# A change to a kernel

A Trainium2 kernel in raw Bass. Each change is traced through the code before it is run; then its result is given, and at the end why.

## The inputs

From the reference program:

~~~python
D_MODEL = 1024
BATCH = 1
SEQ = 512
DEPTH = 1
CHUNK = 64
Q_BLOCK = 128
POOL_WIDTH = D_MODEL // 2
POOL_WINDOWS = (2, 4, 8, 16)
N_POOL_GROUPS = len(POOL_WINDOWS)
POOL_GROUP = POOL_WIDTH // N_POOL_GROUPS
SB_HEAD_DIM = 64
SB_HEADS = (D_MODEL // 2) // SB_HEAD_DIM
SB_WIDTH = SB_HEADS * SB_HEAD_DIM
IN_WIDTH = POOL_WIDTH + 3 * SB_WIDTH
N_BRANCHES = 2
D_FF = 4 * D_MODEL
RMS_EPS = 1e-6
DEPTH_2 = 2
N_META = 16
N_A_LAYERS = DEPTH_2 // 2
N_B_LAYERS = DEPTH_2 - N_A_LAYERS
NORM_EPS = 1e-6
GDN_QK_HEADS = 8
GDN_V_HEADS = 16
GDN_DK = 128
GDN_DV = 128
GDN_CONV = 4
GDN_CHUNK = 64
GDN_QK_W = GDN_QK_HEADS * GDN_DK
GDN_V_W = GDN_V_HEADS * GDN_DV
GDN_CONV_W = 2 * GDN_QK_W + GDN_V_W
GDN_IN_W = GDN_CONV_W + GDN_V_W + 2 * GDN_V_HEADS
MLA_HEADS = 16
MLA_NOPE = 128
MLA_ROPE = 64
MLA_V = 128
MLA_Q_RANK = 256
MLA_KV_RANK = 128
MLA_QK = MLA_NOPE + MLA_ROPE
MLA_V_W = MLA_HEADS * MLA_V
MLA_IN_W = MLA_Q_RANK + MLA_V_W
ROPE_THETA = 10000.0
def setup_inputs(seed=0):
    out = dict(first_inputs(seed))
    for name, value in second_inputs(seed + 1).items():
        if name != "x":
            out[name + "_2"] = value
    return out
def setup_inputs(seed=0):
    import zlib
    import numpy as np
    out = dict(_drawn_inputs(seed))
    spreads = {}
    factors = {'pool_scale': 3.732,
     'b_gate': 8.0,
     'g_post_mix': 3.021,
     'g_pre_mlp': 3.278,
     'g_post_mlp': 3.426,
     'pre_norm_2': 2.696,
     'post_norm_2': 3.822,
     'gdn_out_norm_2': 5.064,
     'kv_norm_2': 5.725,
     'kv_latent_norm_2': 5.904,
     'mla_q_latent_norm_2': 8.0}
    for name, (base, spread) in spreads.items():
        noise = np.random.default_rng([zlib.crc32(name.encode()), seed]).standard_normal(out[name].shape)
        drawn = base * np.exp(spread * noise) if base else spread * noise
        out[name] = __import__('jax').numpy.asarray(drawn.astype(out[name].dtype))
    for name, factor in factors.items():
        out[name] = (out[name] * factor).astype(out[name].dtype)
    return out
~~~

## The kernel

This version passes the check below. Parts that the changes do not touch are left out, as marked.

~~~python
import concourse.bass as bass
import numpy as np
from concourse import mybir
from contextlib import ExitStack
F32 = mybir.dt.float32
FR = mybir.dt.float32r
BF16 = mybir.dt.bfloat16
ALU = mybir.AluOpType
ACT = mybir.ActivationFunctionType
AX = mybir.AxisListType
P = 128
D = 1024
KT = D // P
SEQ, META = 512, 16
T = META + SEQ
HALF = T // 2
PW = KT * P
RING = 4
AHEAD = 2
NG = 4
HG = 4
UNITS = tuple((2 * p + a, i) for p in range(2) for a, i in
              ((0, 0), (1, 2), (0, 1), (1, 3), (1, 0), (0, 2), (1, 1), (0, 3)))
CHUNKS = 5
LATER = CHUNKS - 1
# ... lines 26 to 33 left out
P_KV = P_GDN + 64
P_MLA = P_KV + 4
# ... lines 36 to 47 left out
BLK = 16
# ... lines 49 to 59 left out
ROTATED = tuple((slice(32 * (q ^ 1), 32 * (q ^ 1) + 32), slice(32 * q, 32 * q + 32)) for q in range(4))
# ... lines 61 to 73 left out
def tokens(c):
    return (0, META) if c == 0 else (META + P * (c - 1), P)
def two(ap):
    return ap.rearrange("p (a b) -> p a b", a=2)
def build(nc, A, out):
    ctx = ExitStack()
    with ctx:
# ... lines 81 to 83 left out
        wsp = sb("wsp", RING * 2 * PW, FR)[:].rearrange("p (s h n) -> p s h n", s=RING, h=2)
        with nc.sbuf_tensor("y_late", [P, KT * T], FR) as late:
# ... lines 86 to 91 left out
        mats_all = sb("mats", (NMAT + 1) * P)
        mats = mats_all[:, 0:NMAT * P].rearrange("p (m n) -> p m n", m=NMAT)
        def level_mask(l, n):
            at = mats[0:n, META_LEVELS, BLK * l:BLK * (l + 1)] if n == META else \
# ... lines 96 to 100 left out
        with nc.sbuf_tensor("decay_r", [P, 2 * T], FR) as decay_t:
            GR = decay_t[:, 0:2 * SEQ].rearrange("p (b n) -> p b n", b=2)
        rope_all = sb("rope", 2 * T)
        rope = rope_all[:].rearrange("p (a t) -> p a t", a=2)
        small = sb("small", 768)
        with nc.sbuf_tensor("wp_s", [P, 1024], FR) as wpt:
            wp_s = wpt[:].rearrange("p (h n) -> p h n", h=2)
        qs_f = sb("qs_f", 1024)
        with nc.sbuf_tensor("wba_s", [P, 2 * 256 + 96], FR) as wba_all:
            pass
        wba_f = sb("wba_f", 2 * 256 + 96)
        wba_s = wba_all[:, 0:512].rearrange("p (h k n) -> p h k n", h=2, k=KT)
        ones_r = sb("ones_r", 2 * P, FR)[:].rearrange("p (m n) -> p m n", m=2)
        mats_b = sb("mats_b", 3 * P, BF16)[:].rearrange("p (m n) -> p m n", m=3)
        HS = sb("h_split", 2 * KT * T, FR)[:].rearrange("p (h k t) -> p h k t", h=2, k=KT)
        sm_all = sb("sm", 6 * CHUNKS * (16 + HG))
        sm = sm_all[:, 0:6 * CHUNKS * 16].rearrange("p (a c n) -> p a c n", a=6, c=CHUNKS)
        smg = sm_all[:, 6 * CHUNKS * 16:].rearrange("p (a c n) -> p a c n", a=6, c=CHUNKS)
        gate_rs = sm_all[:, 0:SEQ]
# ... lines 120 to 125 stand in the diff
        OV = sb("ov", 2 * KT * T)
        with nc.sbuf_tensor("aux", [P, 3200], FR) as AUX:
            pass
        AX2 = sb("aux_f", 3200)
# ... lines 130 to 132 left out
        PS = ctx.enter_context(nc.psum_tensor("ps", [P, 8, 512], F32))
        def acc2(b):
            return PS[:, b:b + 2, 0:HALF]
# ... lines 136 to 138 left out
        N1 = norm_scratch(F, 6208, SEQ)
        N2 = norm_scratch(OV, 0, T)
        N2r = norm_scratch(OV, 0, SEQ)
        NK = norm_scratch(F, 4224, T)
# ... lines 143 to 186 left out
        S = quad(OV, 7680)
        CL = (quad(F, 8448), quad(AX2, 2560), quad(OV, 7680))
# ... lines 189 to 191 left out
        lane_wt = row_wt = F[:, 9040:9296]
        lane_tmp = F[:, 8976:9040]
# ... lines 194 to 201 left out
            return mats[:, m, :].rearrange("p (b j) -> p b j", j=BLK).unsqueeze(1)\
                .to_broadcast([P, HG, P // BLK, BLK])
        VB, KD, R, VN, QD, SQO, RO = (quad(OV, 512 * i) for i in range(7))
# ... lines 205 to 212 stand in the diff
        qlat = tuple(v[:, 0:SEQ] for v in NK["tmp"])
        qsq = tuple(v[:, 0:SEQ] for v in NK["sq"])
        qrs = NK["sum"][:, 0:SEQ]
        ckv = AUX[:, 0:2 * T].rearrange("p (h t) -> p h t", h=2)
        cq = AUX[:, 2 * T:2 * T + 4 * SEQ].rearrange("p (h k t) -> p h k t", h=2, k=2)
# ... lines 218 to 224 left out
        rq = (OV[:, 528:1040], OV[:, 1040:1552])
        VT = OV[:, 1552:4112].rearrange("p (c n) -> p c n", c=CHUNKS)
        YM = yt[:, 4112:8208].rearrange("p (h k t) -> p h k t", h=2, k=4)
        mz = (qs_f[:, 0:SEQ], qs_f[:, SEQ:2 * SEQ], spare[:, 1280:1792], spare[:, 128:640])
# ... lines 229 to 236 left out
        def sem(name):
            if name not in sems:
                sems[name] = ctx.enter_context(nc.semaphore(name))
            return sems[name]
        landed = [sem(f"landed{i}") for i in range(RING)]
        hi_ready = sem("hi_ready")
        lo_ready = sem("lo_ready")
        used = sem("panel_used")
# ... lines 245 to 248 left out
        def turn(p, i, length):
            return p if i is None else p + i * length
        def split_high(act, p, i=None, length=0):
            s = p % RING
            rounds = 16 * (p // RING + 1)
            act.wait_ge(landed[s], rounds if i is None else rounds + i * (16 * length // RING))
            if p >= RING:
                act.wait_ge(used, turn(p - RING + 1, i, length))
            act.activation(wsp[:, s, 0, :], raw[:, s, :], ACT.Copy).then_inc(hi_ready, 1)
        def split_low(pool, p, i=None, length=0):
            s = p % RING
            pool.wait_ge(hi_ready, turn(p + 1, i, length))
            pool.tensor_tensor(wsp[:, s, 1, :], raw[:, s, :], wsp[:, s, 0, :].bitcast(F32),
                               ALU.subtract).then_inc(lo_ready, 1)
        def mm3(pe, o, wh, wl, xh, xl, start, stop):
            pe.matmul(o, wh, xh, start=start, stop=False)
            pe.matmul(o, wh, xl, start=False, stop=False)
            return pe.matmul(o, wl, xh, start=False, stop=stop)
# ... lines 267 to 275 left out
        def tile_512(pe, p, b, x, i=None, length=0, x_ready=None, signal=True):
            pe.wait_ge(lo_ready, turn(p + 1, i, length))
# ... lines 278 to 282 left out
            last.then_inc(used, 1)
        def tile_T(pe, p, b, x, i=None, length=0, x_ready=None):
            pe.wait_ge(lo_ready, turn(p + 1, i, length))
# ... lines 286 to 289 left out
            last.then_inc(used, 1)
# ... lines 291 to 310 left out
        def added(tag, k):
            if k in POOL_ADDS:
                return sem("norm_added_pool"), nth("norm_added_pool", tag, POOL_ADDS.index(k) + 1)
# ... lines 314 to 318 left out
        def norm_square(act, tag, src, N, kt, ready=None):
# ... lines 320 to 327 left out
        def norm_sum_step(dve, tag, N, kt):
# ... lines 329 to 331 left out
            dve.tensor_tensor(N["sum"], N["sq"][0] if kt == 1 else N["sum"], N["sq"][kt % 2],
                              ALU.add).then_inc(sem("norm_sum"), 1)
# ... lines 334 to 356 left out
        def norm_rsqrt(act, tag, N, wide, b=4, to=None):
# ... lines 358 to 365 left out
            act.activation(N["rs"] if to is None else to, N["rs"], ACT.Exp, scale=-0.5).then_inc(sem("norm_rs"), 1)
# ... lines 367 to 380 left out
        def norm_high(act, tag, N, at):
            for kt in range(KT):
                act.wait_ge(sem("norm_scaled"), nth("norm_scaled", tag, kt + 1))
                act.activation(at(0, kt), N["tmp"][kt % 2], ACT.Copy).then_inc(sem("norm_hi"), 1)
# ... lines 385 to 397 left out
        def gained_high(act, tag, kt, dst, src, gain, ready=None):
            if ready is not None:
                act.wait_ge(*ready)
            act.activation(dst, src, ACT.Copy, scale=col(gain, kt)).then_inc(sem("norm_hi"), 1)
        def gained_low(dve, tag, kt, dst, src, gain, hi):
            dve.wait_ge(sem("norm_hi"), nth("norm_hi", tag, kt + 1))
            dve.scalar_tensor_tensor(out=dst, in0=src, scalar=col(gain, kt), in1=hi.bitcast(F32),
                                     op0=ALU.mult, op1=ALU.subtract).then_inc(sem("norm_lo"), 1)
        def norm_add_odd(pool, tag, N, c):
            for kt in POOL_ADDS:
                pool.wait_ge(sem("norm_branch"), nth("norm_branch", tag, kt + 1))
                pool.tensor_tensor(X[:, kt, c], X[:, kt, c], N["tmp"][1], ALU.add)\
                    .then_inc(sem("norm_added_pool"), 1)
        REAL, ALL = slice(META, T), slice(0, T)
        def hs(c):
            return lambda part, kt: HS[:, part, kt, c]
# ... lines 414 to 421 left out
        def gdn_groups(group):
            for g in range(NG):
                group(g, g == 0)
# ... lines 425 to 430 stand in the diff
            group(0, True)
            with engine.Fori(1, NG) as g:
                group(g, False)
# ... lines 434 to 436 left out
        def sigmoid(act, count, buf, out_ap):
# ... lines 438 to 440 left out
            act.activation(out_ap, buf, ACT.Exp, scale=-1.0).then_inc(sem("sigmoid"), 1)
# ... lines 442 to 448 left out
        def gst(i, n, k):
            return i * n + k
# ... lines 451 to 467 left out
        def tail_done(h, k):
            if k in POOL_ADDS:
                return sem("norm_added_pool"), nth("norm_added_pool", "nD", len(POOL_ADDS) * h + POOL_ADDS.index(k) + 1)
            return sem("norm_added"), nth("norm_added", "nD", len(DVE_ADDS) * h + DVE_ADDS.index(k) + 1)
# ... lines 472 to 490 left out
        def mix_added(h, k):
            if k in POOL_ADDS:
                return sem("norm_added_pool"), nth("norm_added_pool", "nA", len(POOL_ADDS) * h + POOL_ADDS.index(k) + 1)
            return sem("norm_added"), nth("norm_added", "nA", len(DVE_ADDS) * h + DVE_ADDS.index(k) + 1)
# ... lines 495 to 500 left out
        def _(sp):
            for q in range(4):
                sp.dma_start(X[:, 2 * q:2 * q + 2, META:T], A["x"][:, 2 * q:2 * q + 2, :]).then_inc(sem(f"x_in{q}"), 16)
            sp.dma_start(cols[:, :], A["cols"]).then_inc(sem("consts_in"), 16)
            sp.dma_start(mats[:, 0:NEG_TRIL_16, :], A["mats"][:, 0:NEG_TRIL_16, :]).then_inc(sem("consts_in"), 16)
# ... lines 506 to 509 left out
            sp.dma_start(X[:, :, 0:META], A["meta"]).then_inc(sem("late_in"), 16)
# ... lines 511 to 514 left out
            def refill(p, i=None, length=0):
                sp.wait_ge(lo_ready, turn(p + 1, i, length))
                src = A["w"][p + RING] if i is None else \
                    A["w"][bass.ds(i * length + (p + RING), 1)].rearrange("a p n -> p (a n)")
                sp.dma_start(raw[:, p % RING, :], src).then_inc(landed[p % RING], 16)
# ... lines 520 to 522 left out
            def gdn_group(g, first):
                def weights(j):
                    refill(turn(*gdn_panel(j, g)))
                def m_out(c):
                    sp.wait_ge(sem("g_m1"), gst(g, CHUNKS, ORDER.index(c) + 1))
# ... lines 528 to 583 left out
        def _(pool):
# ... lines 585 to 608 left out
            def gdn_group(g, first):
                def low(j):
                    p, i, length = gdn_panel(j, g)
# ... lines 612 to 655 left out
                    pool.wait_ge(sem("z_lo"), gst(g, 4, 0))
# ... lines 657 to 681 left out
            def mla_group(g, first):
                for j in range(MLA_FIRST if first else 12):
                    p, i, length = mla_panel(j, g)
# ... lines 685 to 694 left out
        def _(act):
# ... lines 696 to 912 left out
            def gdn_group(g, first):
                def split_ahead(j):
                    p, i, length = gdn_panel(j, g)
# ... lines 916 to 938 left out
                def decays(c):
# ... lines 940 to 944 left out
                    for h in range(HG):
                        act.activation(e[:, h, :], PS[0:n, DECAY_BANK[c], h * P:h * P + n], ACT.Abs,
                                       scale=1.0 if c else -1.0,
# ... lines 948 to 1039 left out
                def norm_o(c):
                    n = tokens(c)[1]
                    at = gst(g, CHUNKS, c + 1)
# ... lines 1043 to 1049 left out
                def exp_z(t):
# ... lines 1051 to 1053 left out
                    act.activation(zsig, zrow[t], ACT.Exp, scale=-1.0).then_inc(sem("sig_exp"), 1)
                def sigmoid_z(t):
                    sigmoid(act, nth_z(g, t), zsig, zsig)
                def high_y(t):
                    act.wait_ge(sem("z_y0"), gst(g, 4, t + 1))
                    act.wait_ge(sem("z_y"), gst(g, 4, t + 1))
                    act.activation(YX[:, 0, t, :], zrow[t], ACT.Copy).then_inc(sem("z_hi"), 1)
                for c in range(CHUNKS):
                    n = tokens(c)[1]
                    at = gst(g, CHUNKS, c + 1)
                    if c:
                        act.wait_ge(sem("g_gr2"), gst(g, LATER, c))
                        if c > 1:
                            act.wait_ge(sem("g_o"), at - 1)
                        act.activation(QD[:, :, 0:n], bank(2, n), ACT.Exp, scale=-1.0).then_inc(sem("g_eg"), 1)
                        norm_o(c - 1)
                    act.wait_ge(sem("g_vn"), at)
                    if c:
                        act.wait_ge(sem("g_o"), at - 1)
                    act.activation(VN[0:n, :, :], PS[0:n, 3, :].rearrange("p (h n) -> p h n", h=HG),
                                   ACT.Copy).then_inc(sem("g_vns"), 1)
# ... lines 1075 to 1078 left out
                    act.wait_ge(sem("g_o"), at)
# ... lines 1080 to 1085 left out
                else:
                    p, i, length = gdn_panel(15, g)
                    act.wait_ge(used, turn(p + 1, i, length))
# ... lines 1089 to 1099 left out
            act.wait_ge(used, P_KV)
# ... lines 1101 to 1106 left out
            act.dma_start(rope, A["rope"]).then_inc(sem("rows_moved"), 16)
# ... lines 1108 to 1119 left out
            act.activation(two(rt[0]), acc2(0), ACT.Ln, bias=col("eps")).then_inc(sem("lat_act"), 1)
            act.wait_ge(sem("lat_act"), 2)
            act.activation(rt[0], rt[0], ACT.Exp, scale=-0.5).then_inc(sem("lat_act"), 1)
# ... lines 1123 to 1125 left out
            act.activation(ckv[:, 0, :], rt[1], ACT.Copy).then_inc(sem("lat_act"), 1)
            act.activation(gate_rs, NK["rs"][:, META:T], ACT.Copy).then_inc(sem("lat_act"), 1)
# ... lines 1128 to 1133 left out
            act.activation(qrs, qrs, ACT.Exp, scale=-0.5).then_inc(sem("lat_act"), 1)
            for t in range(2):
                act.wait_ge(sem("lat_dve"), 10 + 2 * t)
                act.activation(cq[:, 0, t, :], qlat[t], ACT.Copy).then_inc(sem("lat_act"), 1)
            SCALE = float(192 ** -0.5)
            def mla_group(g, first):
                last_panel = MLA_FIRST if first else 12
                def split_ahead(j):
                    if j < last_panel:
                        p, i, length = mla_panel(j, g)
                        split_high(act, p + AHEAD, i, length)
                def exp_z(t):
                    act.wait_ge(sem("z_copy"), gst(g, 4, 16 + t + 1))
                    if t:
# ... lines 1148 to 1157 stand in the diff
                        act.activation(YM[:, 0, t, :], mz[t], ACT.Copy).then_inc(sem("z_hi"), 1)
                split_ahead(2)
# ... lines 1160 to 1167 stand in the diff
                    if u < 16:
                        b, i = u % 2, UNITS[u][1]
                        act.wait_ge(sem("m_nmx"), gst(g, 16, u + 1))
                        if u >= 2:
                            act.wait_ge(sem("m_pt"), gst(g, 16, u - 1))
                        if i < 3:
                            s_ap = PS[:, 4 + 2 * b, 0:META + P * (i + 1)]
                            p_ap = PR[b][:, 0:META + P * (i + 1)]
                        else:
                            s_ap, p_ap = acc2(4 + 2 * b), two(PR[b])
                        act.activation(p_ap, s_ap, ACT.Exp, bias=tiny[:, b:b + 1],
                                       accum_out=tiny[:, 2 + b:3 + b]).then_inc(sem("m_p"), 1)
                    if 1 <= u <= 16 and u % 2 == 0:
# ... lines 1181 to 1183 left out
                            act.wait_ge(sem("m_o"), gst(g, 16, v - 1))
                        act.activation(PT[1][0:META, 0, :], PS[0:META, 3, 0:P], ACT.Copy)\
                           .then_inc(sem("m_pt0"), 1)
                    if u >= 2:
# ... lines 1188 to 1194 stand in the diff
                    if u in (3, 5, 7, 9):
                        sigmoid(act, nth_mz(g, (u - 3) // 2), mzsig, mzsig)
                    if u >= 2 and u % 2 == 0:
                        split_ahead(4 + u // 2)
            mla_loop(act, mla_group)
            act.wait_ge(sem("z_y"), 32)
            for t in range(4):
                act.activation(YM[:, 0, t, :], mz[t], ACT.Copy).then_inc(sem("z_hi"), 1)
# ... lines 1203 to 1210 left out
            def tail_rsqrt(h):
# ... lines 1212 to 1215 left out
                act.activation(tail_rs(h), N2r["rs"][:, r], ACT.Exp, scale=-0.5).then_inc(sem("norm_rs"), 1)
# ... lines 1217 to 1224 left out
        def _(dve):
# ... lines 1226 to 1245 left out
            dve.tensor_tensor(wba_s[:, 1, :, :], wba_raw.rearrange("p (k n) -> p k n", k=KT),
                              wba_s[:, 0, :, :].bitcast(F32), ALU.subtract).then_inc(sem("wp_lo"), 1)
# ... lines 1248 to 1250 left out
            def pool_front(g):
# ... lines 1252 to 1266 left out
                dve.scalar_tensor_tensor(out=r, in0=src[:, PADC:], scalar=1.0 / w, in1=pa[:, PADC:],
                                         op0=ALU.mult, op1=ALU.subtract).then_inc(sem("pool_a"), 1)
# ... lines 1269 to 1461 left out
            def gdn_group(g, first):
                def tile_used(j):
                    p, i, length = gdn_panel(j, g)
# ... lines 1465 to 1497 left out
                def gram(b, c):
                    if c == 0:
                        return PS[0:META, b, 0:2 * P].rearrange("p (h n) -> p h n", h=2)[:, :, 0:META]
                    at = 2 * P * ((c - 1) % 2)
# ... lines 1502 to 1659 left out
                    dve.wait_ge(sem("z_hi"), gst(g, 4, t + 1))
                    dve.tensor_tensor(YX[:, 1, t, :], zrow[t], YX[:, 0, t, :].bitcast(F32), ALU.subtract)\
                       .then_inc(sem("z_lo"), 1)
# ... lines 1663 to 1673 left out
                for c in range(CHUNKS):
                    o, n = tokens(c)
                    at, later = gst(g, CHUNKS, c + 1), gst(g, LATER, c)
# ... lines 1677 to 1715 left out
                    if c < LATER:
                        dve.wait_ge(sem("g_su"), gst(g, LATER, c + 1))
                        if c:
                            dve.wait_ge(sem("g_s1"), gst(g, LATER - 1, c))
                            dve.tensor_tensor(S, SD, bank(5, P, P), ALU.add).then_inc(sem("g_s"), 1)
# ... lines 1721 to 1737 left out
            for m in range(8):
                if m % 2:
                    dve.wait_ge(used, P_KV - 4 + m // 2 + 1)
# ... lines 1741 to 1752 left out
            for k in range(KT):
# ... lines 1754 to 1758 left out
                if k in DVE_ADDS:
                    dve.wait_ge(sem("x_in1" if k > 1 else "x_in0"), 32)
                    dve.wait_ge(sem("norm_branch"), nth("norm_branch", "nC", k + 1))
                    dve.tensor_tensor(X[:, k, :], X[:, k, :], NK["tmp"][k % 2], ALU.add).then_inc(sem("norm_added"), 1)
# ... lines 1763 to 1770 left out
            dve.wait_ge(used, P_KV + 2)
            dve.wait_ge(sem("norm_rs"), nth("norm_rs", "n4", 1))
            dve.tensor_tensor(two(rt[1]), acc2(0), two(NK["rs"]), ALU.mult).then_inc(sem("lat_dve"), 1)
# ... lines 1774 to 1776 left out
            dve.tensor_tensor(two(rk[0]), acc2(2), two(rope[:, 0, :]), ALU.mult).then_inc(sem("lat_dve"), 1)
# ... lines 1778 to 1781 left out
            dve.tensor_tensor(rk[0], rk[0], rk[1], ALU.add).then_inc(sem("lat_dve"), 1)
            dve.wait_ge(sem("lat_dve"), 4)
            dve.tensor_tensor(krope, rk[0], NK["rs"], ALU.mult).then_inc(sem("lat_dve"), 1)
            def scaled_latent(t):
                dve.wait_ge(used, P_KV + 2 + t + 1)
                dve.tensor_tensor(qlat[t], PS[:, 6 + t, :], NK["rs"][:, META:T], ALU.mult).then_inc(sem("lat_dve"), 1)
# ... lines 1788 to 1795 left out
            for t in range(2):
# ... lines 1797 to 1800 left out
                dve.tensor_tensor(cq[:, 1, t, :], qlat[t], cq[:, 0, t, :].bitcast(F32), ALU.subtract)\
                   .then_inc(sem("lat_dve"), 1)
            dve.wait_ge(sem("acc_zero"), 3)
            def low_y(t, count):
                dve.wait_ge(sem("z_hi"), count)
                dve.tensor_tensor(YM[:, 1, t, :], mz[t], YM[:, 0, t, :].bitcast(F32), ALU.subtract)\
                   .then_inc(sem("z_lo"), 1)
            def mla_group(g, first):
                def panel_used(j):
# ... lines 1810 to 1833 stand in the diff
                def silu_z(t):
                    dve.wait_ge(sem("z_copy"), gst(g, 4, 16 + t + 1))
                    dve.wait_ge(sem("sigmoid"), nth_mz(g, t))
                    dve.tensor_tensor(mz[t], mz[t], mzsig, ALU.mult).then_inc(sem("z_silu"), 1)
# ... lines 1838 to 1844 stand in the diff
                    else:
                        dve.wait_ge(sem("out_half"), gst(g, 4, 4 + 4 * NG + m // 2 + 1 - 4))
                    dve.wait_ge(sem("m_add"), gst(g, 8, m + 1 - 8))
                    dve.tensor_tensor(accT[:, m, REAL], accT[:, m, REAL], PS[:, FILL[m % 2], :], ALU.add)\
                       .then_inc(sem("m_add"), 1)
                for u in range(17):
                    if u < 16:
                        b, i, at = u % 2, UNITS[u][1], gst(g, 16, u + 1)
                        dve.wait_ge(sem("m_s"), at)
                        s_ap = PS[:, 4 + 2 * b, 0:META + P * (i + 1)] if i < 3 else acc2(4 + 2 * b)
                        dve.tensor_reduce(tiny[:, 4 + b:5 + b], s_ap, AX.X if i < 3 else AX.XY, ALU.max)\
                           .then_inc(sem("m_mx"), 1)
                        dve.wait_ge(sem("m_mx"), at)
                        dve.tensor_scalar(tiny[:, b:b + 1], tiny[:, 4 + b:5 + b], -1.0, None, ALU.mult)\
# ... lines 1859 to 1867 stand in the diff
                        silu_z(u // 2 - 2)
                    if u >= 9 and not first:
                        add_out(u - 9)
                    if u < 16:
                        dve.wait_ge(sem("m_p"), at)
                        dve.reciprocal(tiny[:, 6 + b:7 + b], tiny[:, 2 + b:3 + b]).then_inc(sem("m_rd"), 1)
                        dve.wait_ge(sem("m_rd"), at)
                        w = META + P * (i + 1)
# ... lines 1876 to 1895 left out
            def tail_add(h, m):
# ... lines 1897 to 1900 left out
                dve.tensor_tensor(accT[:, m, c], accT[:, m, c], tail_bank(h, m), ALU.add).then_inc(sem("m_add"), 1)
            def tail_sum_step(h, k):
# ... lines 1903 to 1907 left out
                dve.tensor_tensor(total, N2r["sq"][0][:, r] if k == 1 else total, N2r["sq"][k % 2][:, r],
                                  ALU.add).then_inc(sem("norm_sum"), 1)
            def tail_norm(h, k):
# ... lines 1911 to 1918 left out
                if k in DVE_ADDS:
                    dve.wait_ge(*tail_branch(h, k))
                    dve.tensor_tensor(X[:, k, c], X[:, k, c], tmp, ALU.add).then_inc(sem("norm_added"), 1)
# ... lines 1922 to 1937 left out
        def _(pe):
# ... lines 1939 to 1951 left out
            for kt in range(KT):
                pe.wait_ge(*split_ready("n1", kt + 1))
                for m in range(2):
                    last = mm3(pe, PS[:, m, :], *panel(P_U + m, kt), HS[:, 0, kt, REAL], HS[:, 1, kt, REAL],
                               kt == 0, kt == KT - 1)
                    if kt == KT - 1:
                        last.then_inc(used, 1)
# ... lines 1959 to 2164 left out
            def gdn_group(g, first):
                def ready(j):
                    p, i, length = gdn_panel(j, g)
                    pe.wait_ge(lo_ready, turn(p + 1, i, length))
                def part(j, kt):
                    return panel(gdn_panel(j, g)[0], kt)
# ... lines 2171 to 2193 left out
                def grams(b, c, t):
                    o, n = tokens(c)
                    for q in range(2):
                        if c == 0:
                            dst = PS[0:n, 4, (t + q) * P:(t + q) * P + n]
                        else:
                            at = (2 * ((c - 1) % 2) + q) * P
# ... lines 2201 to 2423 left out
                def norm_o(c):
                    n = tokens(c)[1]
                    at = gst(g, CHUNKS, c + 1)
# ... lines 2427 to 2444 left out
                            pe.wait_ge(sem("z_lo"), gst(g, 4, kt + 1 - 4))
# ... lines 2446 to 2448 left out
                for c in range(CHUNKS):
                    o, n = tokens(c)
                    at, later = gst(g, CHUNKS, c + 1), gst(g, LATER, c)
# ... lines 2452 to 2473 left out
                    else:
                        gate_half(3, 0)
                        pe.wait_ge(sem("g_vb"), at)
# ... lines 2477 to 2487 left out
                    if c:
                        pe.wait_ge(sem("g_qd"), later)
                        pe.wait_ge(sem("g_store"), at - 1)
# ... lines 2491 to 2493 left out
                    pe.wait_ge(sem("g_vns"), at)
# ... lines 2495 to 2513 left out
            for t in range(4):
                pe.wait_ge(lo_ready, P_KV - 4 + t + 1)
                for half in range(2):
# ... lines 2517 to 2519 left out
                    for kt in range(4):
                        if m == 0:
                            pe.wait_ge(sem("z_lo"), 4 * NG - 4 + kt + 1)
                        last = mm3t(pe, 2 * half, *panel(P_KV - 4 + t, 4 * half + kt), YX, kt, kt == 0, kt == 3)
                    last.then_inc(used if half else sem("out_half"), 1)
# ... lines 2525 to 2527 left out
            for kt in range(KT):
                pe.wait_ge(*split_ready("n4", kt + 1))
                for t in range(2):
                    last = mm3t(pe, 2 * t, *panel(P_KV + t, kt), Y, kt, kt == 0, kt == KT - 1)
                    if kt == KT - 1:
                        last.then_inc(used, 1)
# ... lines 2534 to 2552 left out
            def mla_group(g, first):
                def panel_split(j):
                    p, i, length = mla_panel(j, g)
                    pe.wait_ge(lo_ready, turn(p + 1, i, length))
                def part(j, kt):
                    return panel(mla_panel(j, g)[0], kt)
                def fill_z(t, half):
                    if half == 0:
                        panel_split(3 + t)
                        if t >= 2:
                            pe.wait_ge(sem("z_copy"), gst(g, 4, 16 + t - 1))
                    for kt in range(4 * half, 4 * half + 4):
                        last = mm3(pe, PS[:, FILL[t % 2], :], *part(3 + t, kt), HS[:, 0, kt, REAL], HS[:, 1, kt, REAL],
                                   kt == 0, kt == KT - 1)
                    if half:
                        last.then_inc(used, 1)
                def fill_out(m):
                    if m % 2 == 0:
                        panel_split(7 + m // 2)
                    if m < 2:
                        pe.wait_ge(sem("z_copy"), gst(g, 4, 16 + 3 + m))
# ... lines 2574 to 2581 stand in the diff
                def fill(k):
                    if k < 8:
                        fill_z(k // 2, k % 2)
                    elif not first:
                        fill_out(k - 8)
                panel_split(0)
# ... lines 2588 to 2627 stand in the diff
                        [(4 + 2 * b, 0, HALF), (5 + 2 * b, HALF, T)]
                def nope_scores(u):
# ... lines 2630 to 2638 stand in the diff
                    for bank_, lo_, hi_ in key_parts(u):
                        pe.matmul(PS[:, bank_, 0:hi_ - lo_], QR[r, h // 2, P * i:P * i + P], krope[r, lo_:hi_],
                                  start=False, stop=True)
                def mask_scores(u):
                    bank_, lo_, hi_ = key_parts(u)[-1]
# ... lines 2644 to 2649 stand in the diff
                            each(u + 1)
                    if 1 <= u < 16:
                        fill(u)
                    if 1 <= u <= 16:
# ... lines 2654 to 2659 left out
                        for c in range(i + 2):
                            o, n = tokens(c)
# ... lines 2662 to 2680 left out
                pe.matmul(PS[:, 7, 0:2], part(j, 0)[0], cq[:, 0, 0, 0:2],
                          start=True, stop=True).then_inc(used, 1)
            mla_loop(pe, mla_group)
            def tail_tile(h, m):
# ... lines 2685 to 2692 left out
                for kt in range(4):
                    if h == 0 and m == 0:
                        pe.wait_ge(sem("z_lo"), 28 + kt + 1)
# ... lines 2696 to 2712 left out
def host_layout(inp):
# ... lines 2714 to 2721 left out
    def packed(w):
        t = tiles(w)
        per = KT // t.shape[2]
        t = t.reshape(t.shape[0] // per, per, P, t.shape[2], P).transpose(0, 2, 1, 3, 4)
        return t.reshape(-1, P, PW)
# ... lines 2727 to 2739 left out
    for g in range(NG):
        for a, n in ((1024 + 256 * g, 256), (256 * g, 256), (2048 + 512 * g, 512), (4096 + 512 * g, 512)):
            out.append(whole(gin[:, a:a + n]))
        if g:
            out.append(packed(gout[512 * (g - 1):512 * g]))
    out.append(packed(gout[512 * (NG - 1):]))
    down = f["kv_w_down_2"]
    x1, x2 = down[:, 128:160], down[:, 160:192]
    out.append(whole(np.concatenate([down[:, 0:128], x1, x2, x1, x2], axis=1)))
    win = f["mla_w_in_2"][0]
    out.append(whole(win[:, 0:256]))
    up = f["kv_w_up_2"].reshape(128, 16, 2, 128)
    qup = f["mla_w_q_up_2"][0].reshape(256, 16, 192)
    wo = f["mla_w_out_2"][0]
    def mla_out(g):
# ... lines 2755 to 2764 stand in the diff
        out.append(np.zeros((1, P, PW), np.float32))
    out.append(mla_out(NG - 1))
    w = np.concatenate(out, axis=0)
    assert w.shape[0] == STREAM
    def column(v):
        return v.reshape(-1, P).T
    inv = (1.0 / np.arange(1, 17)).astype(np.float32)
    vec = [column(f["g_pre_mix"]), column(f["pool_scale"]), column(f["b_gate"]), column(f["g_post_mix"]),
# ... lines 2773 to 2775 left out
           column(f["gdn_out_norm_2"][0]), np.full((P, 1), 1e-6, np.float32), np.tile(inv, (P, 1))]
    conv = f["gdn_conv_w_2"][0].T.reshape(32, P, 4)
    order = [t for g in range(NG) for t in (8 + 2 * g, 9 + 2 * g, 2 * g, 2 * g + 1,
                                            16 + 4 * g, 17 + 4 * g, 18 + 4 * g, 19 + 4 * g)]
    conv = conv[order].transpose(1, 0, 2).reshape(P, NG * 32)
# ... lines 2781 to 2783 left out
    mats = [a == b, a <= b, -1.0 * (a >= b), -one, one, np.where(a >= b, -1e30, 0.0),
            np.where(b > a, -1e30, 0.0), one / 1024, one / 128, one / 256]
# ... lines 2786 to 2789 left out
    mats = np.stack([np.asarray(m, np.float32) for m in mats], axis=1)
# ... lines 2791 to 2793 left out
    rope = np.stack([np.tile(cos, (4, 1)), np.tile(np.concatenate([sin, -sin]), (2, 1))], axis=1)
# ... lines 2795 to 2813 left out
~~~

## The check

Each version is built for the chip and then run in the instruction-level simulator with its race detector on. The run must end, and the outputs must be finite and agree with the reference within bounds. A version can fail by a data race, a semaphore race, a deadlock, NaN or inf, wrong values, a read of memory that it has not written, or a refusal by the build. The simulator fills memory that was never written with NaN and refuses most reads of bytes that still belong to an earlier tile.

## Change 1, to the kernel above

~~~diff
--- before.py
+++ after.py
@@ -120,6 +120,8 @@
         cwg = sb("cwg", 32)
         negb = sb("negb", 16)
         tiny = sb("tiny", 16)
+        with nc.sbuf_tensor("work_r", [P, 9408], FR) as work_r:
+            pass
         F = sb("work", 9408)
         with nc.sbuf_tensor("y_split", [P, 2 * KT * T], FR) as yt:
             Y = yt[:].rearrange("p (h k t) -> p h k t", h=2, k=KT)
@@ -205,8 +207,9 @@
         SD = quad(OV, 4112)
         zrow = (small[:, 0:T], wba_f[:, 0:T], F[:, 8448:8448 + T], AX2[:, 2560:2560 + T])
         zsig = OV[:, 3584:3584 + T]
-        KN = F[:, 4224:4224 + 4 * T].rearrange("p (h t) -> p h t", h=HG)
-        QN = F[:, 6336:6336 + 4 * SEQ].rearrange("p (h t) -> p h t", h=HG)
+        QL = work_r[:, 4224:4224 + 8 * SEQ].rearrange("p (a h t) -> p a h t", a=2, h=HG)
+        attended = F[:, 4224:4224 + 4 * SEQ].rearrange("p (h t) -> p h t", h=HG)
+        FOLD = (6, 7)
         QR = F[:, 8384:8384 + 2 * SEQ].rearrange("p (h t) -> p h t", h=2)
         rt = (F[:, 7392:7392 + T], F[:, 7920:7920 + T])
         rk = (F[:, 8448:8448 + T], wba_f[:, 0:T])
@@ -425,6 +428,10 @@
         def mla_panel(j, g):
             return (P_MLA + j, None, 0) if isinstance(g, int) and g == 0 else \
                 (P_MLA + MLA_FIRST - 12 + j, g, 12)
+        VALUES = (4, 1, 2, 0, 3)
+        def folded(g, part_, a):
+            s = mla_panel(2, g)[0] % RING
+            return wsp[:, s, part_, a * SEQ:(a + 1) * SEQ]
         def o_bank(b):
             return PS[:, 3, 256:256 + P] if b else PS[:, 0, 384:384 + P]
         def mla_loop(engine, group):
@@ -1148,10 +1155,13 @@
                         act.wait_ge(sem("z_silu"), gst(g, 4, 16 + t))
                     act.activation(mzsig, mz[t], ACT.Exp, scale=-1.0).then_inc(sem("sig_exp"), 1)
                 split_ahead(0)
-                act.wait_ge(sem("m_kn"), gst(g, 1, 1))
-                for h in range(HG):
-                    act.activation(two(KN[:, h, :]), acc2(2 * h), ACT.Copy).then_inc(sem("kn_ev"), 1)
+                act.wait_ge(sem("m_fold"), gst(g, 1, 1))
+                for a, b in enumerate(FOLD):
+                    act.activation(folded(g, 0, a), PS[:, b, :], ACT.Copy).then_inc(sem("act_head"), 1)
                 split_ahead(1)
+                p, i, length = mla_panel(1, g)
+                act.wait_ge(used, turn(p + 1, i, length))
+                act.activation(QR[:, 1, :], PS[:, 4, :], ACT.Copy, scale=SCALE).then_inc(sem("act_head"), 1)
                 act.wait_ge(sem("z_y"), gst(g, 4, 16))
                 if not first:
                     for t in range(4):
@@ -1160,8 +1170,8 @@
                 p, i, length = mla_panel(2, g)
                 act.wait_ge(used, turn(p + 1, i, length))
                 for h in range(HG):
-                    act.activation(QN[:, h, :], PS[:, 1 + h, :], ACT.Copy, scale=SCALE)\
-                       .then_inc(sem("qn_ev"), 1)
+                    act.activation(QL[:, 0, h, :], PS[:, h, :], ACT.Copy, scale=SCALE)\
+                       .then_inc(sem("act_head"), 1)
                 split_ahead(3)
                 split_ahead(4)
                 for u in range(18):
@@ -1188,7 +1198,7 @@
                         v = u - 2
                         b, (h, i) = v % 2, UNITS[v]
                         act.wait_ge(sem("m_o"), gst(g, 16, v + 1))
-                        act.activation(QN[:, h, P * i:P * i + P], o_bank(b), ACT.Copy)\
+                        act.activation(attended[:, h, P * i:P * i + P], o_bank(b), ACT.Copy)\
                            .then_inc(sem("m_oev"), 1)
                     if u in (2, 4, 6, 8):
                         exp_z(u // 2 - 1)
@@ -1810,24 +1820,47 @@
                     p, i, length = mla_panel(j, g)
                     dve.wait_ge(used, turn(p + 1, i, length))
                 panel_used(0)
-                for c in range(CHUNKS):
+                scale = float(192 ** -0.5)
+                def take_values(c):
                     n = tokens(c)[1]
-                    dve.tensor_copy(VT[0:n, c, :], PS[0:n, c, :]).then_inc(sem("v_ev"), 1)
+                    dve.tensor_copy(VT[0:n, c, :], PS[0:n, c, :]).then_inc(sem("dve_head"), 1)
+                for c in VALUES[0:3]:
+                    take_values(c)
+                for a, b in enumerate(FOLD):
+                    dve.wait_ge(sem("act_head"), gst(g, 7, a + 1))
+                    dve.tensor_tensor(folded(g, 1, a), PS[:, b, :], folded(g, 0, a).bitcast(F32), ALU.subtract)\
+                       .then_inc(sem("dve_head"), 1)
+                for c in VALUES[3:]:
+                    take_values(c)
                 panel_used(1)
-                for q in range(2):
-                    if q:
-                        dve.wait_ge(sem("qr_done"), gst(g, 2, 1))
-                    dve.scalar_tensor_tensor(out=rq[0], in0=PS[:, 5 + q, :], scalar=float(192 ** -0.5),
-                                             in1=rope[:, 0, META:T], op0=ALU.mult, op1=ALU.mult)\
-                       .then_inc(sem("qr_t"), 1)
-                    for a, b in ROTATED:
-                        last = dve.scalar_tensor_tensor(out=rq[1][b, :], in0=PS[a, 5 + q, :],
-                                                        scalar=float(192 ** -0.5), in1=rope[a, 1, META:T],
-                                                        op0=ALU.mult, op1=ALU.mult)
-                    last.then_inc(sem("qr_t"), 1)
-                    dve.wait_ge(sem("qr_t"), gst(g, 4, 2 * q + 2))
-                    dve.tensor_tensor(QR[:, q, :], rq[0], rq[1], ALU.add)\
-                       .then_inc(sem("qr_done"), 1)
+                dve.scalar_tensor_tensor(out=rq[0], in0=PS[:, 5, :], scalar=scale, in1=rope[:, 0, META:T],
+                                         op0=ALU.mult, op1=ALU.mult).then_inc(sem("qr_t"), 1)
+                for a, b in ROTATED:
+                    last = dve.scalar_tensor_tensor(out=rq[1][b, :], in0=PS[a, 5, :], scalar=scale,
+                                                    in1=rope[a, 1, META:T], op0=ALU.mult, op1=ALU.mult)
+                last.then_inc(sem("qr_t"), 1)
+                dve.wait_ge(sem("qr_t"), gst(g, 4, 2))
+                dve.tensor_tensor(QR[:, 0, :], rq[0], rq[1], ALU.add).then_inc(sem("qr_done"), 1)
+                for h in range(HG):
+                    dve.wait_ge(sem("act_head"), gst(g, 7, h + 4))
+                    dve.scalar_tensor_tensor(out=QL[:, 1, h, :], in0=PS[:, h, :], scalar=scale,
+                                             in1=QL[:, 0, h, :].bitcast(F32), op0=ALU.mult, op1=ALU.subtract)\
+                       .then_inc(sem("dve_head"), 1)
+                def rotate_later(k):
+                    if k < 2:
+                        if k == 0:
+                            dve.wait_ge(sem("act_head"), gst(g, 7, 3))
+                        for a, b in ROTATED[2 * k:2 * k + 2]:
+                            last = dve.tensor_tensor(mz[3][b, :], QR[a, 1, :], rope[a, 1, META:T], ALU.mult)
+                        if k:
+                            last.then_inc(sem("qr_t"), 1)
+                    elif k == 2:
+                        dve.wait_ge(sem("qr_t"), gst(g, 4, 3))
+                        dve.tensor_tensor(QR[:, 1, :], QR[:, 1, :], rope[:, 0, META:T], ALU.mult)\
+                           .then_inc(sem("qr_t"), 1)
+                    else:
+                        dve.wait_ge(sem("qr_t"), gst(g, 4, 4))
+                        dve.tensor_tensor(QR[:, 1, :], QR[:, 1, :], mz[3], ALU.add).then_inc(sem("qr_done"), 1)
                 def copy_z(t):
                     panel_used(3 + t)
                     dve.tensor_tensor(mz[t], PS[:, FILL[t % 2], :], gate_rs, ALU.mult).then_inc(sem("z_copy"), 1)
@@ -1838,7 +1871,7 @@
                 def gate_y(t):
                     dve.wait_ge(sem("z_silu"), gst(g, 4, 16 + t + 1))
                     dve.wait_ge(sem("m_oev"), gst(g, 16, UNITS.index((t, 3 if t % 2 == 0 else 1)) + 1))
-                    dve.tensor_tensor(mz[t], QN[:, t, :], mz[t], ALU.mult).then_inc(sem("z_y"), 1)
+                    dve.tensor_tensor(mz[t], attended[:, t, :], mz[t], ALU.mult).then_inc(sem("z_y"), 1)
                 def add_out(m):
                     if m % 2:
                         panel_used(7 + m // 2)
@@ -1859,9 +1892,11 @@
                            .then_inc(sem("m_nmx"), 1)
                     if u in (2, 4, 6, 8):
                         copy_z(u // 2 - 1)
-                    if u in (1, 3, 4, 5) and not first:
-                        t = (1, 3, 4, 5).index(u)
+                    if u in (0, 1, 3, 5) and not first:
+                        t = {0: 3, 1: 0, 3: 1, 5: 2}[u]
                         low_y(t, gst(g, 4, 16 - 4 + t + 1))
+                    if u < 4:
+                        rotate_later(u)
                     if u in (3, 5, 7, 9):
                         clamp(dve, nth_mz(g, (u - 3) // 2), mzsig)
                     if u in (4, 6, 8, 10):
@@ -2574,8 +2609,8 @@
                     else:
                         pe.wait_ge(sem("m_add"), gst(g, 8, m - 1))
                     for kt in range(4):
-                        if m == 0:
-                            pe.wait_ge(sem("z_lo"), gst(g, 4, 16 - 4 + kt + 1))
+                        if m == 0 and kt == 0:
+                            pe.wait_ge(sem("z_lo"), gst(g, 4, 16))
                         last = mm3(pe, PS[:, FILL[m % 2], :], *part(7 + m // 2, 4 * (m % 2) + kt),
                                    YM[:, 0, kt, :], YM[:, 1, kt, :], kt == 0, kt == 3)
                     last.then_inc(used if m % 2 else sem("out_half"), 1)
@@ -2588,40 +2623,42 @@
                 if not first:
                     pe.wait_ge(sem("z_copy"), gst(g, 4, 16))
                     pe.wait_ge(sem("m_add"), gst(g, 8, 0))
-                for h in (2, 3, 0, 1):
-                    if h == 1 and first:
+                s = P_MLA % RING
+                for c in VALUES:
+                    o = tokens(c)[0]
+                    if c == 3 and first:
                         pe.wait_ge(sem("lat_act"), 8)
-                    if h == 0 and not first:
+                    if c == 0 and not first:
                         pe.wait_ge(sem("m_oev"), gst(g, 16, 0))
-                    for a in range(2):
-                        c = slice(a * HALF, (a + 1) * HALF)
-                        last = mm3(pe, PS[:, 2 * h + a, 0:HALF], *part(0, h), ckv[:, 0, c], ckv[:, 1, c],
-                                   True, True)
-                last.then_inc(sem("m_kn"), 1)
-                s = P_MLA % RING
-                for c in range(CHUNKS):
-                    o = tokens(c)[0]
-                    pe.wait_ge(sem("kn_ev"), gst(g, 4, c // 2 + 1))
                     last = mm3(pe, PS[:, c, :], ckv[:, 0, o:o + P], ckv[:, 1, o:o + P],
                                wsp[:, s, 0, 512:1024], wsp[:, s, 1, 512:1024], True, True)
                 last.then_inc(used, 1)
+                panel_split(2)
+                for h in range(HG):
+                    for kt in range(2):
+                        at = P * (2 * (h % 2) + kt)
+                        last = mm3(pe, PS[:, FOLD[h // 2], at:at + P], *part(2, 2 * h + kt), *part(0, h), True, True)
+                last.then_inc(sem("m_fold"), 1)
                 if first:
                     pe.wait_ge(sem("lat_dve"), 13)
-                for q in range(2):
-                    panel_split(1 + q)
-                    pe.wait_ge(sem("kn_ev"), gst(g, 4, 4))
-                    if q:
-                        pe.wait_ge(sem("v_ev"), gst(g, 5, 5))
-                    for h in range(HG if q else 2):
-                        b = 1 + h if q else 5 + h
-                        for kt in range(2):
-                            last = mm3(pe, PS[:, b, :], *part(1 + q, 2 * h + kt),
-                                       cq[:, 0, kt, :], cq[:, 1, kt, :], kt == 0, kt == 1)
-                    last.then_inc(used, 1)
+                panel_split(1)
+                for h, b in enumerate((5, 4)):
+                    if h:
+                        pe.wait_ge(sem("dve_head"), gst(g, 11, 1))
+                    for kt in range(2):
+                        last = mm3(pe, PS[:, b, :], *part(1, 2 * h + kt),
+                                   cq[:, 0, kt, :], cq[:, 1, kt, :], kt == 0, kt == 1)
+                last.then_inc(used, 1)
+                pe.wait_ge(sem("dve_head"), gst(g, 11, 7))
+                for h in range(HG):
+                    for kt in range(2):
+                        last = mm3(pe, PS[:, h, :], *part(2, 2 * h + kt),
+                                   cq[:, 0, kt, :], cq[:, 1, kt, :], kt == 0, kt == 1)
+                last.then_inc(used, 1)
                 pe.wait_ge(sem("qr_t"), gst(g, 4, 2))
                 fill(0)
-                pe.wait_ge(sem("qn_ev"), gst(g, 4, 4))
-                pe.wait_ge(sem("qr_done"), gst(g, 2, 2))
+                pe.wait_ge(sem("dve_head"), gst(g, 11, 9))
+                pe.wait_ge(sem("qr_done"), gst(g, 2, 1))
                 def key_parts(u):
                     i, b = UNITS[u][1], u % 2
                     return [(4 + 2 * b, 0, META + P * (i + 1))] if i < 3 else \
@@ -2630,9 +2667,10 @@
                     h, i = UNITS[u]
                     if u >= 2:
                         pe.wait_ge(sem("m_p"), gst(g, 16, u - 1))
+                    r = slice(P * i, P * i + P)
                     for bank_, lo_, hi_ in key_parts(u):
-                        pe.matmul(PS[:, bank_, 0:hi_ - lo_], QN[:, h, P * i:P * i + P], KN[:, h, lo_:hi_],
-                                  start=True, stop=False)
+                        mm3(pe, PS[:, bank_, 0:hi_ - lo_], QL[:, 0, h, r], QL[:, 1, h, r],
+                            ckv[:, 0, lo_:hi_], ckv[:, 1, lo_:hi_], True, False)
                 def rope_scores(u):
                     h, i = UNITS[u]
                     r = slice(64 * (h % 2), 64 * (h % 2) + 64)
@@ -2644,6 +2682,10 @@
                     pe.matmul(PS[:, bank_, hi_ - lo_ - P:hi_ - lo_], mats_b[:, 0, :], mats_b[:, 2, :],
                               start=False, stop=True, skip_group_check=True).then_inc(sem("m_s"), 1)
                 for u in range(18):
+                    if u == 1:
+                        pe.wait_ge(sem("dve_head"), gst(g, 11, 11))
+                    if u == 8:
+                        pe.wait_ge(sem("qr_done"), gst(g, 2, 2))
                     if u < 16 and u % 2 == 0:
                         for each in (nope_scores, rope_scores, mask_scores):
                             each(u)
@@ -2755,10 +2797,11 @@
         return packed(wo[512 * g:512 * (g + 1)])
     for g in range(NG):
         h = slice(4 * g, 4 * g + 4)
-        out.append(packed(np.concatenate([up[:, h, 0].reshape(128, 512), up[:, h, 1].reshape(128, 512)], axis=1)))
+        keys = up[:, h, 0].transpose(2, 1, 0).reshape(128, 512)
+        out.append(packed(np.concatenate([keys, up[:, h, 1].reshape(128, 512)], axis=1)))
         r = qup[:, h, 128:192]
         out.append(packed(np.concatenate([r.reshape(256, 256), np.zeros((256, 256), np.float32)], axis=1)))
-        out.append(packed(qup[:, h, 0:128].reshape(256, 512)))
+        out.append(packed(qup[:, h, 0:128].transpose(2, 1, 0).reshape(128, 1024)))
         out.append(whole(win[:, 256 + 512 * g:256 + 512 * (g + 1)]))
         if g:
             out.append(mla_out(g - 1))
~~~

### Trace

**Step 1. The diff in order.**
- `work_r`, an FR tensor of 9408 columns, opens and closes just before `F`.
- `KN`/`QN` become `QL` (FR, columns 4224..8320, halves a=0/1) and `attended` (F 4224..6272). `FOLD` is banks 6 and 7.
- `VALUES` and `folded` (panel 2's slot in `wsp`) are new.
- ScalarE copies the fold, `QR[:,1]` from bank 4, and the `QL` highs; `act_head` counts them.
- The `m_oev` writes go to `attended`.
- VectorE takes values, fold lows and `QL` lows under `dve_head`, and one rope pair under `qr_t`; the second rope pair runs in `rotate_later` with `mz[3]` as scratch.
- `gate_y` reads `attended`. `low_y` runs in order 3,0,1,2 at u=0,1,3,5.
- `fill_out` waits once on `z_lo`.
- TensorE reorders values, fold, rope, latent queries and scores, with waits at u=1 and u=8.
- Host panels 0 and 2 are transposed.

**Step 2. Algebra and layout.** Is the fold the right product? `up[:, h, 0]` is (rank 128, head 4, dim 128). `transpose(2, 1, 0)` gives (dim, head, rank), so part(0,h) is [dim, rank]. `qup[:, h, 0:128]` is (256, 4, 128), and its transpose is (dim, head, 256). Column tile 2h+kt is [dim, query rank kt]. `packed` with one row tile gives `per` = 8 column tiles in one panel, if `tiles` (left out) lays out as its uses imply. A matmul is lhsT.T @ rhs, so the fold is [query rank kt, kv rank]. It lands at bank 6+h//2, column 128·(2(h%2)+kt). For h=3, kt=1 that is bank 7, column 384; copied with a=1 it lands at 512+384 = 896 = 128·7, which is part(2,7). The later `part(2, 2*h+kt)` against `cq` gives [kv rank, tokens], and against `ckv` it gives [queries, keys]. The panel count is unchanged. The formula holds.

**Step 3. Aliasing and dtypes.** `work_r` and `F` have the same size, and the former is released before the latter is allocated, as with the other FR/F32 pairs. `QL` ends at 8320, below `QR` at 8384. Every FR operand (`folded`, `QL`) is written through an FR view. `mm3` outputs stay within one bank: widths are 144, 272, 400, or 264 twice. Rope then adds with start=False and the mask ends it.

**Step 4. Semaphore counts.** `act_head` per group: fold 1,2; `QR` 3; `QL` 4..7. Waits are `a + 1`, 3 and `h + 4`. `dve_head`: values 4,1,2 give 1..3, fold lows 4,5, values 0,3 give 6,7, `QL` lows 8..11. Waits are 1, 7, 9, 11. `qr_t` is 1,2, then k=1 gives 3 and k=2 gives 4; `qr_done` is 1,2. Each semaphore has one producing engine. All counts match for g=0, 1 and 3.

**Step 5. Slot of panel 2.** Could the fold overwrite weights still in use? ScalarE waits `m_fold`, attached to the last fold matmul. `panel_split(2)` had already waited `lo_ready`, so the pool's low write is done. VectorE waits `act_head`. TensorE reads back only after `dve_head` 7. Panel 6 enters the slot after `used` for panel 2. The loop slot is constant since 12 is a multiple of `RING`, so writer and reader name the same slot.

**Step 6. PSUM at the group's start.** Order is 4,1,2,0,3. Bank 4 was last read by the previous group's score users, whose probabilities TensorE consumed. FILL banks are covered by `z_copy` 16 and `m_add` gst(g,8,0). Banks 0 and 3 hold `o_bank`; `c == 0 and not first` waits `m_oev`, and bank 3 follows. In the first group, the `lat_act` 8 wait used to precede banks 2 and 3 together and now precedes only bank 3. Is its reader in bank 2? The lines that fill and read it (1128 to 1133, 2534 to 2552) are left out. `acc2(2)` is read by VectorE before `krope`, and by the printed `lat_dve` counts before the `ckv` low that TensorE needs. This place stays open only for the query-sum bank.

**Step 7. PSUM inside the head.** Rope h=0 goes to bank 5, and h=1 to bank 4 after `dve_head` 1, which is value 4's copy. The latent queries use banks 0..3 after 7, when values 0..3 have been copied. Banks 6 and 7 return to scores after `dve_head` 9, beyond fold lows at 5. Bank 4 scores need `QR[:,1]` evacuated: `dve_head` 9 follows `act_head` 5, which follows 3. `fill(0)` follows `qr_t` 2, the last bank 5 read. FILL is not printed, but only banks freed by then fit the old wait. Transposes and outputs in banks 0..3 start at u=1, behind `dve_head` 11. ScalarE and VectorE take each fold or query bank one after the other.

**Step 8. Early scores.** Units 0..7 use heads 0,1 only, so `dve_head` 9 (low of h=1) and `qr_done` 1 suffice. Units 8 and 9 are head 2 or 3; `u == 8` waits `qr_done` 2, supplied by VectorE at u=3. No cycle appears.

**Step 9. Overwriting `QL` with `attended`.** Unit v writes `attended[:, h, P*i:P*i+P]`, the same columns as `QL[:,0,h]` for that query block, read only by unit v's scores. ScalarE waits `m_o` for v+1, after those scores. In the next group, `QL` highs come after `z_y` 16, so `gate_y` has read `attended`.

**Step 10. `mz[3]` as scratch.** For g>0 at u=0, `low_y(3)` waits `z_hi` 16 and reads `mz[3]`; then k=0 writes it. k=1 completes it, k=3 reads it after `qr_t` 4, and `copy_z(3)` comes at u=8. `low_y(0)`, `low_y(1)`, `low_y(2)` at 1,3,5 precede `copy_z` at 2,4,6. `fill_out` waits all four lows at once, which covers the changed order. For g=0, `spare`'s earlier users are left out. SBUF inputs `QR[a]` and `rope[a]` share a quadrant, so the Trainium skill's VectorE page on two SBUF inputs gives no hang. In-place `QR[:,1]` follows `qr_t` 3.

**Step 11. Scratch and progress.** `QR[:,1]` overlaps `rk[0]`, and `QL` overlaps `qlat`; both writes follow `used` of panels 1 and 2, which is raised by matmuls that follow `lat_dve` 13. Deadlock question: ScalarE splits panel 2 before waiting `m_fold`, and TensorE needs exactly that. It splits panel 3 next, then waits panel 1, already split earlier. Panels 4, 5 and 6 need slots of 0, 1 and 2, used by then. The chain advances.

**Step 12. Weighing.** No printed line yields a fault. The riskiest new access is the in-place fold over panel 2, closed by `act.wait_ge(sem("m_fold"), gst(g, 1, 1))` and `dve_head` 7. The remaining doubts are the unseen bank behind `lat_act` 8 and `spare` in the first group; a fault there would be a data race. The forecast is a pass.

Verdict before the run: it passes the check (chance of passing: 82 in 100).

### Result

The version failed with a data race.

~~~text
RaceCondition: Single-core race (core 0)
WRITE(mats) without proper synchronization with prior op READ(mats) which is DVE instruction #1346, but this WRITE is only synchronized with DVE instructions through #1344.
Prior Instruction I-7165 : DVE TensorTensor wait:S[z_hi]>=R[DVE_tmp_7162] out=[dt.float32r@y_split_set+7696:[[8448, 128], [1, 512]]] in=[dt.float32@mats_set+128:[[2176, 128], [1, 512]], dt.float32@y_split_set+5648:[[8448, 128], [1, 512]]] op=AluOpType.subtract  update:S[z_lo]++1
Current Instruction I-7169 : DVE TensorTensor wait:S[act_head]>=R[DVE_tmp_7166] out=[dt.float32@mats_set+128:[[2176, 32], [1, 512]]] in=[dt.float32@work_set+309952:[[9408, 32], [1, 512]], dt.float32@rope_set+34336:[[1056, 32], [1, 512]]] op=AluOpType.mult 
~~~

## Trying a fix

The prior READ, DVE I-7165, is `low_y(3)`: it reads `mz[3]` (mats from 128) and increments `z_lo`. The current WRITE, I-7169, is the first product of `rotate_later(0)`, into partitions of `mz[3]`. Both run at u=0 for g>0. Their order in the queue is not completion; I-7169 waits only for `act_head` gst(g, 7, 3), which ScalarE raises without regard to that read. So DVE is known complete only through #1344, not #1346. The diff set this off by moving `low_y(3)` to u=0 and making `mz[3]` rope scratch. A repair must await the read: before group g `z_lo` stands at 16 + 4(g-1), so `low_y(3)` makes it gst(g, 4, 13). The first group has no such read. At u=1, 3 and 5 the next unit's `m_mx` wait already precedes each `copy_z`.

~~~diff
--- before.py
+++ after.py
@@ -1851,4 +1851,6 @@
                         if k == 0:
                             dve.wait_ge(sem("act_head"), gst(g, 7, 3))
+                            if not first:
+                                dve.wait_ge(sem("z_lo"), gst(g, 4, 13))
                         for a, b in ROTATED[2 * k:2 * k + 2]:
                             last = dve.tensor_tensor(mz[3][b, :], QR[a, 1, :], rope[a, 1, META:T], ALU.mult)
~~~

The new wait counts the increment attached to the read itself, so the scratch write follows its completion. `low_y(3)` is the first of the group's four lows and precedes the wait in the same queue, so no cycle arises; `first` keeps the wait out of group 0. The count rests on four `z_lo` increments per group, as the `fill_out` wait also assumes. What remains is a later fault hidden by this one, in later groups or the tail. Chance of passing: 84 in 100.

The patched version passed the check.

The run confirms that the added `z_lo` wait clears the race and that the check finds no second fault behind it; the patched version was not run on a chip. The patch cures the fault: the first rotation now follows the completion of the subtract that reads `mz[3]`. It keeps the rest of the change.

## Why change 1 failed

The rule is the check's: between two compute instructions of VectorE, program order does not order a write after an earlier read; a waited semaphore count that includes the increment of the reader, or of a later compute instruction of that engine, does, and so does an explicit drain. Before the change `low_y(3)` ran at `u = 5` and the next write, `copy_z(3)`, came at `u = 8`, behind the `m_mx` waits of the units between.

On a chip this pair is likely safe. The subtract's first SBUF input starts in quadrant 0, the rotation's in quadrant 1 (309952 = 32·9408 + 8896), so by the VectorE page's held model the write starts only after earlier Vector instructions finish. The checker does not credit that; the code's rule is a semaphore.

The trace in hindsight. Step 10 went wrong. It wrote "`low_y(3)` waits `z_hi` 16 and reads `mz[3]`; then k=0 writes it" and closed the place on program order within VectorE, without naming a wait for that read. The kernel's own habit showed that more is needed: `qr_t` 3 is waited before the in-place multiply and `m_mx` before `tensor_scalar`, all on VectorE.

Step 10 did settle that the two SBUF inputs cause no hang, but that is a different question from the overlap with the preceding read. Its statement that the lows at 1, 3, 5 "precede" `copy_z` at 2, 4, 6 rests on program order too; there the conclusion holds, because of the `m_mx` waits. Step 12 ranked the fold as the riskiest access and left as doubts `lat_act` 8 and `spare` in the first group, whereas the fault needs `not first`. Its sentence "No printed line yields a fault" is therefore false: the two accesses and the missing wait are all in printed lines. Step 9 says that `QL[:,0,h]` is read only by the unit's scores, but VectorE reads it too, for the lows in `QL[:,1,h]`; that read is closed by TensorE's wait for `dve_head` 11 at `u == 1`. The counts in step 4 recount correctly.

To carry over. When a change reuses a buffer as scratch and puts its last reader shortly before the new write on the same engine's queue, look for an explicit drain between them or a wait before that write on the reader's own increment or on the increment of a later compute instruction of that engine. A wait on another engine's count supplies the order only if that engine's increment is itself ordered after the read.
